# A change to a kernel

A Trainium2 kernel in Tile for eight cores. Each change is traced through the code before it is run; then its result is given, and at the end why.

## The inputs

From the reference program:

~~~python
D_MODEL = 1024
BATCH = 1
SEQ = 2048
DEPTH = 1
D_MIX = D_MODEL
D_POOL = D_MIX // 2
POOL_WINDOWS = (2, 4, 8, 16)
N_POOL_GROUPS = len(POOL_WINDOWS)
POOL_GROUP = D_POOL // N_POOL_GROUPS
D_CONV = D_MIX - D_POOL
CONV_WIDTH = 3
D_PROJ = D_POOL + 3 * D_CONV
N_EXPERTS = 16
N_EXPERT_GROUPS = 4
EXPERTS_PER_GROUP = N_EXPERTS // N_EXPERT_GROUPS
TOP_K = 2
D_EXPERT = D_MODEL // 2
EXPERT_BLOCK = 128
ALPHA = float((2 * DEPTH) ** 0.25)
BETA = float((8 * DEPTH) ** -0.25)
LN_EPS = 1e-5
kernel_name = "hybrid_pool_conv_grouped_moe_deepnorm"
_drawn_inputs = setup_float32
def setup_float32(seed: int = 0) -> dict:
    key = jax.random.key(0)
    ks = jax.random.split(key, 20)
    f32 = jnp.float32
    nrm = lambda k, shape: jax.random.normal(k, shape, f32)
    return {
        "x": nrm(ks[0], (BATCH, SEQ, D_MODEL)),
        "ln_in_g": 1.0 + 0.02 * nrm(ks[1], (D_MODEL,)),
        "ln_in_b": 0.02 * nrm(ks[2], (D_MODEL,)),
        "w_in": nrm(ks[3], (DEPTH, D_MODEL, D_PROJ)) * D_MODEL ** -0.5,
        "pool_w": nrm(ks[4], (DEPTH, N_POOL_GROUPS, POOL_GROUP, POOL_GROUP)) * POOL_GROUP ** -0.5,
        "pool_scale": 1.0 + 0.1 * nrm(ks[5], (DEPTH, D_POOL)),
        "conv_w": nrm(ks[6], (DEPTH, CONV_WIDTH, D_CONV)) * CONV_WIDTH ** -0.5,
        "conv_b": 0.02 * nrm(ks[7], (DEPTH, D_CONV)),
        "w_out": nrm(ks[8], (DEPTH, D_MIX, D_MODEL)) * (D_MIX ** -0.5 * BETA),
        "ln1_g": 1.0 + 0.02 * nrm(ks[9], (DEPTH, D_MODEL)),
        "ln1_b": 0.02 * nrm(ks[10], (DEPTH, D_MODEL)),
        "w_router": nrm(ks[11], (D_MODEL, N_EXPERTS)) * D_MODEL ** -0.5,
        "router_bias": 0.01 * nrm(ks[12], (N_EXPERTS,)),
        "exp_w1": nrm(ks[13], (DEPTH, N_EXPERTS, D_MODEL, D_EXPERT)) * D_MODEL ** -0.5,
        "exp_w3": nrm(ks[14], (DEPTH, N_EXPERTS, D_MODEL, D_EXPERT)) * D_MODEL ** -0.5,
        "exp_w2": nrm(ks[15], (DEPTH, N_EXPERTS, D_EXPERT, D_MODEL)) * (D_EXPERT ** -0.5 * BETA),
        "ln2_g": 1.0 + 0.02 * nrm(ks[16], (DEPTH, D_MODEL)),
        "ln2_b": 0.02 * nrm(ks[17], (DEPTH, D_MODEL)),
    }
def setup_float32(seed=0):
    import zlib
    import numpy as np
    out = dict(_drawn_inputs(seed))
    spreads = {}
    factors = {}
    for name, (base, spread) in spreads.items():
        noise = np.random.default_rng([zlib.crc32(name.encode()), seed]).standard_normal(out[name].shape)
        drawn = base * np.exp(spread * noise) if base else spread * noise
        out[name] = __import__('jax').numpy.asarray(drawn.astype(out[name].dtype))
    for name, factor in factors.items():
        out[name] = (out[name] * factor).astype(out[name].dtype)
    return out
def setup_inputs():
    return {k: jnp.asarray(v).astype(jnp.bfloat16) for k, v in setup_float32(0).items()}
~~~

## The kernel

This version passes the check below.

~~~python
import contextlib
import numpy as np
import concourse.bass as bass
from concourse import mybir
from concourse.replica_groups import get_cc_xor_peer_info
BF = mybir.dt.bfloat16
F32 = mybir.dt.float32
I32 = mybir.dt.int32
ALU = mybir.AluOpType
ACT = mybir.ActivationFunctionType
AX = mybir.AxisListType
G8 = [list(range(8))]
P = 128
D = 1024
T = 256
H = 16
TH = T + H
C = 48
NB = C // 16
SW = 8 * C + 2
NE = 16
DOWN = (4, 5, 0, 1, 2, 3)
ALPHA = float(2 ** 0.25)
EPS = 1e-5
WINS = (2, 4, 8, 16)
RSQRT_MAGIC = 1597463007.0
def input_shard_spec():
    return {}
def core_table():
    tab = np.zeros((8, P, 65), np.float32)
    for c in range(8):
        tab[c, :, 64] = 0.0 if c == 0 else 1.0
        for g, w in enumerate(WINS):
            for i in range(16):
                n = min(i + 1, w) if c == 0 else w
                tab[c, :, g * 16 + i] = 1.0 / n
    return tab
def const_tables():
    ident = np.eye(P, dtype=np.float32)
    su = np.triu(np.ones((P, P), np.float32), 1)
    ones = np.ones((P, P), np.float32)
    iota1 = np.tile(np.arange(1, C + 1, dtype=np.float32), (P, 1))
    tri = np.zeros((4, 4), np.float32)
    for e in range(4):
        for o in range(4):
            tri[e, o] = 1.0 if o < e else 0.0
    tri = np.tile(tri.reshape(1, 16), (P, 1))
    gk = np.tile(np.array([4, 3, 2, 1], np.float32), (P, 1))
    return np.concatenate([ident, su, ones, iota1, tri, gk], axis=1).astype(np.float32)
def kernel(tc, ins, outs):
    nc = tc.nc
    V = nc.vector
    out = outs[0]
    NCON = 3 * P + C + 20
    ctab = nc.inline_tensor(core_table(), name="core_tab")
    ktab = nc.inline_tensor(const_tables(), name="const_tab")
    with contextlib.ExitStack() as st:
        pw = st.enter_context(tc.sbuf_pool(name="wts", bufs=1))
        pc = st.enter_context(tc.sbuf_pool(name="consts", bufs=1))
        pa = st.enter_context(tc.sbuf_pool(name="acts", bufs=1))
        sb3 = st.enter_context(tc.sbuf_pool(name="stage", bufs=3))
        wk = st.enter_context(tc.sbuf_pool(name="work", bufs=2))
        pp = st.enter_context(tc.psum_pool(name="ps", bufs=2))
        x = ins["x"]
        xb = pa.tile([P, 6, D], BF, name="xb", tag="xb")
        xt = xb[:, 0:2]
        xn = xb[:, 2:4]
        xh = xb[:H, 4]
        xnh = xb[:H, 5]
        vec0 = pc.tile([16, P], BF, name="vec0")
        nc.sync.dma_start(out=vec0[0:8, :], in_=ins["ln_in_g"][:].rearrange("(k p) -> k p", p=P))
        nc.sync.dma_start(out=vec0[8:16, :], in_=ins["ln_in_b"][:].rearrange("(k p) -> k p", p=P))
        pid = nc.sync.partition_id()
        con = pc.tile([P, NCON], BF, name="con")
        nc.gpsimd.dma_start(out=con[:], in_=ktab[:, :])
        vecs = pc.tile([36, P], BF, name="vecs")
        row = 0
        for nm, n in (("ln1_g", 8), ("ln1_b", 8), ("pool_scale", 4), ("conv_w", 12), ("conv_b", 4)):
            a = ins[nm]
            if nm == "conv_w":
                src = a[0].rearrange("w (k p) -> (w k) p", p=P)
            else:
                src = a[0].rearrange("(k p) -> k p", p=P)
            nc.gpsimd.dma_start(out=vecs[row:row + n, :], in_=src)
            row += n
        ident = con[:, 0:P]
        su = con[:, P:2 * P]
        ones = con[:, 2 * P:3 * P]
        iota1 = con[:, 3 * P:3 * P + C]
        tri = con[:, 3 * P + C:3 * P + C + 16]
        gk = con[:, 3 * P + C + 16:3 * P + C + 20]
        idf = pc.tile([P, P], F32, name="idf")
        nc.sync.dma_start(out=xh, in_=x[0, bass.ds(((pid + 7) % 8) * T + (T - H), H), :])
        nc.sync.dma_start(out=xt[:, 0, :], in_=x[0, bass.ds(pid * T, P), :])
        nc.sync.dma_start(out=xt[:, 1, :], in_=x[0, bass.ds(pid * T + P, P), :])
        tab = pc.tile([P, 65], F32, name="tab")
        nc.sync.dma_start(out=tab[:], in_=ctab[bass.ds(pid, 1), :, :].rearrange("o p f -> p (o f)"))
        win = pw.tile([P, 8, 2048], BF, name="win", tag="big")
        wsrc = ins["w_in"][0].rearrange("(k p) f -> p k f", p=P)
        poolw = pc.tile([P, 4, P], BF, name="poolw")
        for lo in (0, 1536, 1024, 512):
            nc.sync.dma_start(out=win[:, :, lo:lo + 512], in_=wsrc[:, :, lo:lo + 512])
            if lo == 0:
                nc.sync.dma_start(out=poolw[:], in_=ins["pool_w"][0].rearrange("g c d -> c g d"))
        bc = {}
        def load_bc(nm):
            t_ = pc.tile([P, D], BF, name="bc_" + nm, tag="bc", bufs=3)
            a = ins[nm]
            a = a[:] if nm.startswith("ln_in") else a[0]
            nc.sync.dma_start(out=t_[:], in_=a.partition_broadcast(P))
            bc[nm] = t_
        load_bc("ln_in_g")
        load_bc("ln_in_b")
        wout = pw.tile([P, 8, D], BF, name="wout", tag="wout")
        for lo in (0, 512):
            nc.sync.dma_start(out=wout[:, :, lo:lo + 512], in_=ins["w_out"][0].rearrange("(k p) f -> p k f", p=P)[:, :, lo:lo + 512])
        wr = pc.tile([P, 8, NE], BF, name="wr")
        nc.sync.dma_start(out=wr[:], in_=ins["w_router"].rearrange("(k p) e -> p k e", p=P))
        rb = pc.tile([P, NE], BF, name="rb")
        nc.sync.dma_start(out=rb[:], in_=ins["router_bias"][:].partition_broadcast(P))
        w1 = [pw.tile([P, 8, 512], BF, name=f"w1_{j}") for j in range(2)]
        w3 = [pw.tile([P, 8, 512], BF, name=f"w3_{j}") for j in range(2)]
        w2 = [pw.tile([P, 4, D], BF, name=f"w2_{j}") for j in range(2)]
        load_bc("ln1_g")
        for j in range(2):
            if j == 1:
                load_bc("ln1_b")
            e = pid * 2 + j
            nc.sync.dma_start(out=w1[j][:], in_=ins["exp_w1"][0, bass.ds(e, 1)].rearrange("o (k p) f -> p (o k) f", p=P))
            nc.sync.dma_start(out=w3[j][:], in_=ins["exp_w3"][0, bass.ds(e, 1)].rearrange("o (k p) f -> p (o k) f", p=P))
            nc.sync.dma_start(out=w2[j][:], in_=ins["exp_w2"][0, bass.ds(e, 1)].rearrange("o (k p) f -> p (o k) f", p=P))
        load_bc("ln2_g")
        load_bc("ln2_b")
        one1 = pc.tile([1, P], F32, name="one1")
        V.memset(one1[:], 1.0)
        warm = pc.tile([1, 2], F32, name="warm")
        nc.scalar.activation(warm[:, 0:1], one1[:, 0:1], ACT.Exp)
        V.tensor_copy(idf[:], ident)
        R = [pp.tile([P, 512], F32, name=f"R{i}", tag=f"R{i}", bufs=1) for i in range(4)]
        Q = [pp.tile([P, 512], F32, name=f"Q{i}", tag=f"Q{i}", bufs=1) for i in range(2)]
        cnt = {"R": 0, "Q": 0}
        def nextR(ring=4, base=0):
            key = "R%d%d" % (ring, base)
            cnt[key] = cnt.get(key, 0) + 1
            return R[base + (cnt[key] - 1) % ring]
        def nextQ():
            cnt["Q"] += 1
            return Q[(cnt["Q"] - 1) % 2]
        def rsqrt_steps(rs, var, eps=EPS):
            v = wk.tile([P, 1], F32, name="rv")
            y = wk.tile([P, 1], F32, name="ry")
            a = wk.tile([P, 1], F32, name="ra")
            return (
                lambda: V.tensor_scalar(v[:], var, 256.0, 256.0 * eps, ALU.mult, ALU.add),
                lambda: V.tensor_scalar(y[:].bitcast(I32), v[:].bitcast(I32), -0.5, RSQRT_MAGIC, ALU.mult, ALU.add),
                lambda: V.scalar_tensor_tensor(a[:], y[:], v[:], y[:], ALU.mult, ALU.mult),
                lambda: V.scalar_tensor_tensor(y[:], a[:], -3.0, y[:], ALU.add, ALU.mult),
                lambda: V.scalar_tensor_tensor(a[:], y[:], v[:], y[:], ALU.mult, ALU.mult),
                lambda: V.scalar_tensor_tensor(rs, a[:], -12.0, y[:], ALU.add, ALU.mult),
            )
        def rsqrt(rs, var):
            for step in rsqrt_steps(rs, var):
                step()
        v0T = pc.tile([P, 16], F32, name="v0T")
        vT = pc.tile([P, 36], F32, name="vT")
        hT = pa.tile([P, 8, TH], BF, name="hT")
        hres = [sb3.tile([P, D], F32, name=f"hres{t}", tag="st") for t in range(2)]
        mvi = pc.tile([P, 3, 2], F32, name="mvi")
        rsi = pc.tile([P, 3], F32, name="rsi")
        nmi = pc.tile([P, 3], F32, name="nmi")
        V.memset(mvi[:], 1.0)
        tv0 = pp.tile([P, 16], BF, name="tv0", tag="sm", bufs=2)
        nc.tensor.transpose(tv0[:], vec0[:, :], con[:16, 0:16])
        V.tensor_copy(v0T[:], tv0[:])
        for i in range(18):
            for lo in ((0, 256) if i < 4 else (0,)):
                nc.tensor.matmul(R[i % 4 if i < 4 else 3][:, lo:lo + 256], ident, con[:, 0:256], start=True, stop=True)
        def stats_in(i):
            if i == 1:
                nc.scalar.activation(xnh, xh, ACT.Identity, scale=-1.0 / (32 * D), accum_out=mvi[:H, 1, 0:1])
                nc.scalar.activation(xnh, xh, ACT.Square, scale=1.0 / 32, bias=mvi[:H, 1, 0:1], accum_out=mvi[:H, 1, 1:2])
            else:
                src = xt[:, i // 2, :]
                s6 = wk.tile([P, 2, 6], F32, name="s6")
                for q in range(2):
                    V.bn_stats(s6[:, q, :], src[:, q * 512:(q + 1) * 512])
                V.bn_aggr(mvi[:, i, :], s6[:])
            rsqrt(rsi[:, i:i + 1], mvi[:, i, 1:2])
            V.scalar_tensor_tensor(nmi[:, i:i + 1], mvi[:, i, 0:1], 32.0 if i == 1 else -1.0, rsi[:, i:i + 1], ALU.mult, ALU.mult)
        def norm_in(i):
            src, dst, p, lo = ((xt[:, 0, :], xn[:, 0, :], P, H), (xh, xnh, H, 0), (xt[:, 1, :], xn[:, 1, :], P, H + P))[i]
            if i != 1:
                V.tensor_scalar(dst[:, 0:512], src[:, 0:512], mvi[:p, i, 0:1], rsi[:p, i:i + 1], ALU.subtract, ALU.mult)
            lo_ = 0 if i == 1 else 512
            nc.scalar.activation(dst[:, lo_:D], src[:, lo_:D], ACT.Identity, scale=rsi[:p, i:i + 1], bias=nmi[:p, i:i + 1])
            tp = pp.tile([P, 8, P], BF, name="tp", tag="sm", bufs=2)
            for k in range(8):
                nc.tensor.transpose(tp[:, k, 0:p], dst[:, k * P:(k + 1) * P], con[:p, 0:p])
            if i == 1:
                th_ = wk.tile([P, 8, H], F32, name="th_", bufs=1)
                V.tensor_tensor(th_[:], tp[:, :, 0:H], v0T[:, 0:8].unsqueeze(2).to_broadcast([P, 8, H]), ALU.mult)
                V.tensor_tensor(th_[:], th_[:], v0T[:, 8:16].unsqueeze(2).to_broadcast([P, 8, H]), ALU.add)
                V.tensor_scalar(hT[:, :, 0:H], th_[:], tab[:, 64:65], None, ALU.mult)
                return
            for k in range(8):
                o_ = hT[:, k, lo:lo + p]
                if k % 2 == 0:
                    V.tensor_scalar(o_, tp[:, k, 0:p], v0T[:, k:k + 1], v0T[:, 8 + k:9 + k], ALU.mult, ALU.add)
                else:
                    nc.scalar.activation(o_, tp[:, k, 0:p], ACT.Identity, scale=v0T[:, k:k + 1], bias=v0T[:, 8 + k:9 + k])
        def residual_in(t):
            i = 2 * t
            nc.gpsimd.tensor_scalar(hres[t][:], xt[:, t, :], mvi[:, i, 0:1], rsi[:, i:i + 1], ALU.subtract, ALU.mult)
            nc.gpsimd.tensor_tensor(hres[t][:], hres[t][:], bc["ln_in_g"][:], ALU.mult)
            nc.gpsimd.tensor_tensor(hres[t][:], hres[t][:], bc["ln_in_b"][:], ALU.add)
        stats_in(1)
        stats_in(0)
        norm_in(0)
        norm_in(1)
        stats_in(2)
        norm_in(2)
        tv = pp.tile([P, 36], BF, name="tv", tag="sm", bufs=2)
        nc.tensor.transpose(tv[:], vecs[:, :], con[:36, 0:36])
        V.tensor_copy(vT[:], tv[:])
        vS = [pa.tile([P, TH], F32, name=f"vS{g}") for g in range(4)]
        zS = [pa.tile([P, TH], F32, name=f"zS{g}") for g in range(4)]
        catT = [pa.tile([P, 8, P], BF, name=f"catT{t}") for t in range(2)]
        def span(t):
            return (0, H + P) if t == 0 else (H + P, TH)
        def proj(ct, lo, hi):
            ps = nextR(2, 0 if lo < P else 2)
            for k in range(8):
                nc.tensor.matmul(ps[:, 0:hi - lo], win[:, k, ct * P:(ct + 1) * P], hT[:, k, lo:hi], start=(k == 0), stop=(k == 7))
            return ps
        pls = {}
        def pool_group(t, g):
            lo, hi = span(t)
            ps = proj(g, lo, hi)
            nc.scalar.copy(vS[g][:, lo:hi], ps[:, 0:hi - lo])
            b0 = t * P
            v = vS[g][:, b0:b0 + H + P]
            cur = v
            W = H + P
            for l in range(g + 1):
                sh = 1 << l
                lo_ = 2 * sh - 1
                nx = wk.tile([P, W], F32, name=f"s{l % 2}")
                V.tensor_tensor(nx[:, lo_:W], cur[:, lo_:W], cur[:, lo_ - sh:W - sh], ALU.add)
                cur = nx
            pl = wk.tile([P, P], BF, name="pl", bufs=7)
            V.scalar_tensor_tensor(pl[:], cur[:, H:W], 1.0 / WINS[g], v[:, H:W], ALU.mult, ALU.subtract)
            if t == 0:
                tm = wk.tile([P, H], F32, name="tm")
                V.tensor_tensor(tm[:], cur[:, H:2 * H], tab[:, g * 16:(g + 1) * 16], ALU.mult)
                V.tensor_tensor(pl[:, 0:H], tm[:], v[:, H:2 * H], ALU.subtract)
            pls[t, g] = pl
        def pool_mix(t, g):
            mx = nextR(2, 2 * t)
            nc.tensor.matmul(mx[:, 0:P], poolw[:, g, :], pls[t, g][:], start=True, stop=True)
            nc.scalar.activation(catT[t][:, g, :], mx[:, 0:P], ACT.Identity, scale=vT[:, 16 + g:17 + g])
        def conv_u(t, j):
            lo, hi = span(t)
            pu = proj(12 + j, lo, hi)
            nc.scalar.copy(zS[j][:, lo:hi], pu[:, 0:hi - lo])
        def conv_z(t, j):
            lo, hi = span(t)
            pz = proj(8 + j, lo, hi)
            V.tensor_tensor(zS[j][:, lo:hi], zS[j][:, lo:hi], pz[:, 0:hi - lo], ALU.mult)
        def conv_out(t, j):
            c0 = H + t * P
            z = zS[j]
            y = wk.tile([P, P], F32, name="y")
            nc.scalar.activation(y[:], z[:, c0:c0 + P], ACT.Identity, scale=vT[:, 28 + j:29 + j], bias=vT[:, 32 + j:33 + j])
            V.scalar_tensor_tensor(y[:], z[:, c0 - 1:c0 + P - 1], vT[:, 24 + j:25 + j], y[:], ALU.mult, ALU.add)
            V.scalar_tensor_tensor(y[:], z[:, c0 - 2:c0 + P - 2], vT[:, 20 + j:21 + j], y[:], ALU.mult, ALU.add)
            pb = proj(4 + j, c0, c0 + P)
            V.tensor_tensor(catT[t][:, 4 + j, :], y[:], pb[:, 0:P], ALU.mult)
        def each(f, t):
            for j in range(4):
                f(t, j)
        g32 = pc.tile([P, 8, NE], F32, name="g32")
        nc.gpsimd.tensor_tensor(g32[:], wr[:], vT[:, 0:8].unsqueeze(2).to_broadcast([P, 8, NE]), ALU.mult)
        b1b = pc.tile([P, 8], BF, name="b1b")
        nc.gpsimd.tensor_copy(b1b[:], vT[:, 8:16])
        bwr = pc.tile([1, NE], F32, name="bwr")
        def router_bias():
            pbw = pp.tile([P, NE], F32, name="pbw", tag="sm", bufs=2)
            for k in range(8):
                nc.tensor.matmul(pbw[0:1, :], b1b[:, k:k + 1], wr[:, k, :], start=(k == 0), stop=(k == 7))
            V.tensor_copy(bwr[:], pbw[0:1, :])
        x1 = [pa.tile([P, D], BF, name=f"x1_{t}") for t in range(2)]
        h1 = x1
        gate = [pa.tile([P, NE], F32, name=f"gate{t}") for t in range(2)]
        PA = [[pa.tile([P, 8, C], BF, name=f"PA{t}{j}") for j in range(2)] for t in range(2)]
        CT = [[pa.tile([P, NB, P], BF, name=f"CT{t}{j}") for j in range(2)] for t in range(2)]
        RX = [[None, None], [None, None]]
        rr = [None, None]
        def ln_tail(halves):
            s6 = wk.tile([P, 2, 6], F32, name="s6")
            for hf in range(2):
                V.bn_stats(s6[:, hf, :], halves[hf])
            return ln_scale(s6)
        def ln_scale(s6):
            mv = wk.tile([P, 2], F32, name="mv")
            V.bn_aggr(mv[:], s6[:])
            rs = wk.tile([P, 1], F32, name="rs")
            rsqrt(rs[:], mv[:, 1:2])
            nm = wk.tile([P, 1], F32, name="nm")
            V.scalar_tensor_tensor(nm[:], mv[:, 0:1], -1.0, rs[:], ALU.mult, ALU.mult)
            return mv, rs, nm
        def out_proj(t, hfs=range(2)):
            pms = []
            for hf in hfs:
                pm = nextQ()
                for k in range(8):
                    nc.tensor.matmul(pm[:], catT[t][:, k, :], wout[:, k, hf * 512:(hf + 1) * 512], start=(k == 0), stop=(k == 7))
                pms.append(pm)
            return pms
        s6s = {}
        def ln_1_half(t, hf, pm):
            r = rr[t] = hres[t]
            if hf == 0:
                s6s[t] = wk.tile([P, 2, 6], F32, name="s6l")
            sl = slice(hf * 512, (hf + 1) * 512)
            V.scalar_tensor_tensor(r[:, sl], r[:, sl], ALPHA, pm[:], ALU.mult, ALU.add)
            V.bn_stats(s6s[t][:, hf, :], r[:, sl])
        def ln_1(t):
            r = rr[t]
            mv, rs, nm = ln_scale(s6s[t])
            last = V.tensor_scalar(r[:, 0:512], r[:, 0:512], mv[:, 0:1], rs[:, :], ALU.subtract, ALU.mult)
            nc.scalar.activation(r[:, 512:D], r[:, 512:D], ACT.Identity, scale=rs[:, :], bias=nm[:, :])
            return last
        def ln_1_h1(t):
            nc.gpsimd.tensor_tensor(h1[t][:], rr[t][:], bc["ln1_g"][:], ALU.mult)
            nc.gpsimd.tensor_tensor(h1[t][:], h1[t][:], bc["ln1_b"][:], ALU.add)
        RS = [None, None]
        RK = [None, None]
        nt = pa.tile([1, 6], I32, name="nt")
        nf = pa.tile([1, 6], F32, name="nf")
        over = pc.tile([1, 1], I32, name="over")
        SX = {}
        def route_logits(t):
            x1T = wk.tile([P, 8, P], F32, name="x1T", tag="xo", bufs=1)
            for q in range(2):
                tx = pp.tile([P, 4, P], F32, name="tx", tag="sm", bufs=2)
                for k in range(4):
                    nc.tensor.transpose(tx[:, k, :], rr[t][:, (4 * q + k) * P:(4 * q + k + 1) * P], idf[:])
                if q == 0:
                    V.tensor_copy(x1T[:, 0:4], tx[:])
                else:
                    nc.scalar.copy(x1T[:, 4:8], tx[:])
            plg = pp.tile([P, NE], F32, name="plg", tag="sm", bufs=2)
            for k in range(8):
                nc.tensor.matmul(plg[:], x1T[:, k, :], g32[:, k, :], start=(k == 0), stop=False)
            nc.tensor.matmul(plg[:], one1[:, :], bwr[:, :], start=False, stop=True)
            return plg
        def route_choose(t, plg):
            rt = lambda shape, nm, dt=F32: wk.tile(shape, dt, name=nm, bufs=1)
            mx = rt([P, 1], "mx")
            V.tensor_reduce(mx[:], plg[:], AX.X, ALU.max, negate=True)
            ex = rt([P, NE], "ex")
            sm = rt([P, 1], "smx")
            nc.scalar.activation(ex[:], plg[:], ACT.Exp, bias=mx[:], accum_out=sm[:])
            V.reciprocal(sm[:], sm[:])
            pr = wk.tile([P, NE], F32, name="pr", bufs=2)
            V.tensor_scalar(pr[:], ex[:], sm[:], None, ALU.mult)
            sel = rt([P, NE], "sel")
            V.tensor_tensor(sel[:], pr[:], rb[:], ALU.add)
            s4 = sel[:].rearrange("p (g e) -> p g e", e=4)
            pairs = rt([P, 4, 6], "pairs")
            V.tensor_tensor(pairs[:, :, 0:3], s4[:, :, 0:3], s4[:, :, 1:4], ALU.add)
            V.tensor_tensor(pairs[:, :, 3:5], s4[:, :, 0:2], s4[:, :, 2:4], ALU.add)
            V.tensor_tensor(pairs[:, :, 5:6], s4[:, :, 0:1], s4[:, :, 3:4], ALU.add)
            gs = rt([P, 4], "gs")
            V.tensor_reduce(gs[:], pairs[:], AX.X, ALU.max)
            oth = s4.unsqueeze(2).to_broadcast([P, 4, 4, 4])
            own = s4.unsqueeze(3).to_broadcast([P, 4, 4, 4])
            cmp = rt([P, 4, 4, 4], "cmp")
            V.tensor_tensor(cmp[:], oth, own, ALU.is_gt)
            ceq = rt([P, 4, 4, 4], "ceq")
            V.tensor_tensor(ceq[:], oth, own, ALU.is_equal)
            gm = rt([P, 1], "gm")
            V.tensor_reduce(gm[:], gs[:], AX.X, ALU.max)
            ceqf = ceq[:].rearrange("p g e o -> p g (e o)")
            V.tensor_tensor(ceqf, ceqf, tri.unsqueeze(1).to_broadcast([P, 4, 16]), ALU.mult)
            V.scalar_tensor_tensor(gs[:], gs[:], gm[:], gk, ALU.is_equal, ALU.mult)
            V.tensor_tensor(cmp[:], cmp[:], ceq[:], ALU.add)
            gm2 = rt([P, 1], "gm2")
            V.tensor_reduce(gm2[:], gs[:], AX.X, ALU.max)
            nb = rt([P, 4, 4], "nb")
            V.tensor_reduce(nb[:], cmp[:], AX.X, ALU.add)
            V.tensor_scalar(gs[:], gs[:], gm2[:], None, ALU.is_equal)
            mg = rt([P, 4, 4], "mg")
            V.tensor_scalar(mg[:], nb[:], 2.0, None, ALU.is_lt)
            M = wk.tile([P, NE], BF, name="M", bufs=2)
            V.tensor_tensor(M[:].rearrange("p (g e) -> p g e", e=4), mg[:], gs[:].unsqueeze(2).to_broadcast([P, 4, 4]), ALU.mult)
            RS[t] = pr, M
        def route_rank(t):
            pr, M = RS[t]
            rt = lambda shape, nm, dt=F32: wk.tile(shape, dt, name=nm, bufs=1)
            prk = pp.tile([P, 2, NE], F32, name="prk", tag="sm", bufs=2)
            nc.tensor.matmul(prk[:, 0, :], su, M[:], start=True, stop=True)
            nc.tensor.matmul(prk[:, 1, :], ones, M[:], start=True, stop=True)
            rk = RK[t] = wk.tile([P, NE], BF, name="rk")
            V.scalar_tensor_tensor(rk[:], prk[:, 0, :], 1.0, M[:], ALU.add, ALU.mult)
            rkv = rk[:].rearrange("p (r j) -> p r j", j=2)
            cnv = prk[:, 1, :].rearrange("p (r j) -> p r j", j=2)
            for j in range(2):
                V.tensor_tensor(PA[t][j][:], iota1.unsqueeze(1).to_broadcast([P, 8, C]), rkv[:, :, j].unsqueeze(2).to_broadcast([P, 8, C]), ALU.is_equal)
                SX[t, j] = sb3.tile([P, 8, SW], BF, name=f"SX{t}{j}", tag="st")
                nc.scalar.copy(SX[t, j][:, :, 8 * C:SW], cnv)
            V.tensor_reduce(nf[:, 3 * t + 2:3 * t + 3], prk[0:1, 1, :], AX.X, ALU.max)
            if t == 1:
                V.tensor_tensor(nf[:, 2:3], nf[:, 2:3], nf[:, 5:6], ALU.max)
                V.tensor_scalar(over[:], nf[:, 2:3], -float(C), 0.0, ALU.add, ALU.max)
        def dispatch(t, j, ks):
            for k in ks:
                pd = (nextQ() if (t, j) == (1, 1) else nextR())[:, 0:8 * C]
                nc.tensor.matmul(pd, x1[t][:, k * P:(k + 1) * P], PA[t][j][:].rearrange("p r c -> p (r c)"), start=True, stop=True)
                o_ = SX[t, j][:, :, k * C:(k + 1) * C]
                pv = pd.rearrange("p (r c) -> p r c", c=C)
                if k in ((), (4, 5, 6, 7), (1, 3, 6), (1, 3, 6))[2 * t + j]:
                    V.tensor_copy(o_, pv)
                else:
                    nc.scalar.copy(o_, pv)
        def dispatch_send(t, j):
            if t == 1 and j == 1:
                RX[t][j] = gath[:, 1].rearrange("p r d -> p (r d)")[:, 0:8 * SW].rearrange("p (r f) -> p r f", r=8)
            else:
                RX[t][j] = pa.tile([P, 8, SW], BF, name=f"RX{t}{j}", tag="rx", bufs=3)[:]
            with tc.collective(replica_groups=G8, shared_outs=[RX[t][j]], sems=1) as cc:
                (recv,) = cc.sems
                cc.remote_dma_broadcast_einops(RX[t][j], SX[t, j][:], remote_sem=recv, rearrange="R p S f -> S p R f")
                cc.wait_inc(recv, 16, acquire=[RX[t][j]])
        def combine_weights(t, after=None):
            pr, M = RS[t]
            rt = lambda shape, nm, dt=F32: wk.tile(shape, dt, name=nm, bufs=1)
            pmk = rt([P, NE], "pmk")
            first = V.tensor_tensor(pmk[:], pr[:], M[:], ALU.mult)
            if after is not None:
                nodep(first, after)
            den = rt([P, 1], "den")
            V.tensor_reduce(den[:], pmk[:], AX.X, ALU.add)
            V.reciprocal(den[:], den[:])
            V.tensor_scalar(gate[t][:], pmk[:], den[:], 1.0 / ALPHA, ALU.mult, ALU.mult)
            gv = gate[t][:].rearrange("p (r j) -> p r j", j=2)
            for j in range(2):
                PG = wk.tile([P, NB, 8, 16], BF, name="PG")
                V.tensor_tensor(PG[:].rearrange("p b r a -> p r b a"), PA[t][j][:].rearrange("p r (b a) -> p r b a", a=16), gv[:, :, j].unsqueeze(2).unsqueeze(3).to_broadcast([P, 8, NB, 16]), ALU.mult)
                pt = pp.tile([P, NB, P], BF, name="pt", tag="sm", bufs=2)
                for b in range(NB):
                    nc.tensor.transpose(pt[:, b], PG[:, b].rearrange("p r a -> p (r a)"), ident)
                V.tensor_copy(CT[t][j][:], pt[:])
        each(pool_group, 0)
        each(conv_u, 0)
        each(conv_z, 0)
        residual_in(0)
        each(pool_mix, 0)
        each(conv_out, 0)
        pms0 = out_proj(0)
        for hf in range(2):
            ln_1_half(0, hf, pms0[hf])
        ln_1(0)
        ln_1_h1(0)
        each(pool_group, 1)
        each(conv_u, 1)
        each(conv_z, 1)
        residual_in(1)
        router_bias()
        each(pool_mix, 1)
        each(conv_out, 1)
        gath = pw.tile([P, 2, 8, D], BF, name="gath", tag="big")
        RY = [None, None]
        zero = {}
        for t in range(2):
            RY[t] = (pw.tile([P, 2, NB, D], BF, name="RY0", tag="wout") if t == 0 else
                     pa.tile([P, 2, NB, D], BF, name="RY1", tag="xb"))
        k_ = {v: nc.tensor.to_reg(v) for v in (1, 8, C, SW)}
        rest = (k_[1], k_[1])
        def nodep(inst, on):
            tc.add_manual_dep(inst.ins, on.ins.name, mybir.DependencyInfo(mybir.DependencyClass.NoSync, mybir.DependencyReason.DATA), reason="shape register")
        SR = {}
        def expert_sizes(t):
            V.tensor_reduce(nf[:, 3 * t:3 * t + 2], RX[t][0][0:1, :, 8 * C:SW].rearrange("p r c -> p c r"), AX.X, ALU.max)
            V.tensor_scalar(nt[:, 3 * t:3 * t + 3], nf[:, 3 * t:3 * t + 3], 2.0, float(C), ALU.max, ALU.min)
            _, ns = nc.values_load_multi_w_load_instructions(nt[0:1, 3 * t:3 * t + 3], engines=[mybir.EngineType.PE], min_val=2, max_val=C, skip_runtime_bounds_check_because="clamped to 2..C by the instruction above")
            for j in range(2):
                n = ns[j]
                u = 2 * t + j
                sr = [nc.tensor.shape_register(3 * u + i) for i in range(3)]
                SR[t, j] = sr, nc.tensor.move_shape(sr, [
                    [(k_[1], n), (k_[SW], k_[8]), rest, rest],
                    [(k_[1], n), (k_[C], k_[8]), rest, rest],
                    [(k_[1], (n + 31) // 64 * 510 + 2), rest, rest, rest]])
            sr = nc.tensor.shape_register(12 + t)
            SR[t] = sr, nc.tensor.move_shape([sr], [[(k_[1], (ns[2] + 31) // 64 * 510 + 2), rest, rest, rest]])
        hids = {}
        def expert_up(t, j, hts):
            u = 2 * t + j
            X = RX[t][j]
            sr, ms = SR[t, j]
            if u not in hids:
                hids[u] = wk.tile([P, 4, NB, 8, 16], BF, name="hid")
            hid = hids[u]
            for ht in hts:
                hs = slice(ht * P, (ht + 1) * P)
                p1, p3 = (nextR()[:, 0:8 * C].rearrange("p (r c) -> p r c", c=C) for _ in range(2))
                for pt, w in ((p1, w1), (p3, w3)):
                    for k in range(8):
                        mm = nc.tensor.matmul(pt.shape_from_register(sr[1]), w[j][:, k, hs], X[:, :, k * C:(k + 1) * C].shape_from_register(sr[0]), start=(k == 0), stop=(k == 7))
                        nodep(mm, ms)
                th = wk.tile([P, 8, C], F32, name="th")
                nc.scalar.activation(th[:], p1, ACT.Silu)
                V.tensor_tensor(hid[:, ht].rearrange("p b r a -> p r b a"), th[:].rearrange("p r (b a) -> p r b a", a=16), p3.rearrange("p r (b a) -> p r b a", a=16), ALU.mult)
        SY = {}
        def expert_down(t, j, groups):
            u = 2 * t + j
            hid = hids[u]
            sr, ms = SR[t, j]
            if u not in SY:
                SY[u] = sb3.tile([P, NB, D], BF, name=f"SY{t}{j}", tag="st")
            for g in groups:
                b, hf = g // 2, g % 2
                sl = slice(hf * 512, (hf + 1) * 512)
                py = nextR() if b == 2 else nextQ()
                for k in range(4):
                    lhsT = hid[:, k, b].rearrange("p r a -> p (r a)")
                    if b == 2:
                        mm = nc.tensor.matmul(py[:].shape_from_register(sr[2]), lhsT, w2[j][:, k, sl].shape_from_register(sr[2]), start=(k == 0), stop=(k == 3))
                        nodep(mm, ms)
                    else:
                        nc.tensor.matmul(py[:], lhsT, w2[j][:, k, sl], start=(k == 0), stop=(k == 3))
                (nc.scalar.copy if hf == 0 else V.tensor_copy)(SY[u][:, b, sl], py[:])
        def expert_send(t, j):
            u = 2 * t + j
            dst = RY[t][:, j]
            with tc.collective(replica_groups=G8, shared_outs=[dst], sems=1) as cc:
                (recv,) = cc.sems
                cc.remote_dma_broadcast_einops(dst, SY[u][:], remote_sem=recv, rearrange="R (S a) b c -> S (R a) b c")
                cc.wait_inc(recv, 16, acquire=[dst])
        def overflow(top):
            with tc.If(top > 0, preferred_fallthrough_block=False):
                hh = wk.tile([P, 8, 2, P], BF, name="hh", tag="xo", bufs=1)
                hx = wk.tile([P, 4, 2, P], BF, name="hx", tag="hid")
                fac = wk.tile([P, 2, NE], F32, name="fac", bufs=1)
                for t in range(2):
                    for q in range(2):
                        tx = pp.tile([P, 4, P], BF, name="txh", tag="sm", bufs=2)
                        for k in range(4):
                            nc.tensor.transpose(tx[:, k, :], h1[t][:, (4 * q + k) * P:(4 * q + k + 1) * P], ident)
                        V.tensor_copy(hh[:, 4 * q:4 * q + 4, t, :], tx[:])
                    V.tensor_scalar(fac[:, t, :], RK[t][:], float(C) + 0.5, None, ALU.is_gt)
                    V.tensor_tensor(fac[:, t, :], fac[:, t, :], gate[t][:], ALU.mult)
                wg = gath[:, 0].rearrange("p r d -> p (r d)")
                a1, a3 = (wg[:, lo:lo + 4096].rearrange("p (k f) -> p k f", f=512) for lo in (0, 4096))
                a2 = wg[:, 0:4096].rearrange("p (k f) -> p k f", f=D)
                with tc.For_i(0, NE) as e:
                    nc.sync.dma_start(out=a1, in_=ins["exp_w1"][0, bass.ds(e, 1)].rearrange("o (k p) f -> p (o k) f", p=P))
                    nc.sync.dma_start(out=a3, in_=ins["exp_w3"][0, bass.ds(e, 1)].rearrange("o (k p) f -> p (o k) f", p=P))
                    for ht in range(4):
                        hs = slice(ht * P, (ht + 1) * P)
                        p1, p3 = (nextR()[:, 0:2 * P] for _ in range(2))
                        for pt, w in ((p1, a1), (p3, a3)):
                            for k in range(8):
                                nc.tensor.matmul(pt, w[:, k, hs], hh[:, k].rearrange("p t n -> p (t n)"), start=(k == 0), stop=(k == 7))
                        th = wk.tile([P, 2 * P], F32, name="thx", tag="th")
                        nc.scalar.activation(th[:], p1, ACT.Silu)
                        V.tensor_tensor(hx[:, ht].rearrange("p t n -> p (t n)"), th[:], p3, ALU.mult)
                    nc.sync.dma_start(out=a2, in_=ins["exp_w2"][0, bass.ds(e, 1)].rearrange("o (k p) f -> p (o k) f", p=P))
                    for t in range(2):
                        for hf in range(2):
                            sl = slice(hf * 512, (hf + 1) * 512)
                            py = nextQ()
                            for k in range(4):
                                nc.tensor.matmul(py[:], hx[:, k, t, :], a2[:, k, sl], start=(k == 0), stop=(k == 3))
                            V.scalar_tensor_tensor(h1[t][:, sl], py[:], fac[:, t, bass.ds(e, 1)], h1[t][:, sl], ALU.mult, ALU.add)
        pfs = {}
        def combine(t, js):
            for hf in range(2):
                if (t, hf) not in pfs:
                    pfs[t, hf] = nextR()
                pf = pfs[t, hf]
                if 0 in js:
                    nc.tensor.matmul(pf[:], ident, h1[t][:, hf * 512:(hf + 1) * 512], start=True, stop=False)
                for j in js:
                    for b in (2, 0, 1):
                        y = RY[t][:, j, b, hf * 512:(hf + 1) * 512]
                        if b == 2:
                            mm = nc.tensor.matmul(pf[:].shape_from_register(SR[t][0]), CT[t][j][:, b, :], y.shape_from_register(SR[t][0]), start=False, stop=False)
                            nodep(mm, SR[t][1])
                        else:
                            nc.tensor.matmul(pf[:], CT[t][j][:, b, :], y, start=False, stop=(j == 1 and b == 1))
        def send_to_rank0(cc, recv, dst, src, rows):
            for arm in tc.SwitchCoreId([mybir.EngineType.Pool, mybir.EngineType.SP], n=128):
                r = arm.logical % 8
                if r == 0:
                    n = sum(bin(get_cc_xor_peer_info(arm.logical ^ q, q, node_id_4=arm.node_id_4).peer_dma_mask).count("1") for q in range(1, 8))
                    cc.wait_entry_barrier(synchronizes=[dst])
                    cc.wait_inc(recv, n, acquire=[dst])
                    nc.sync.dma_start(out=rows[:, 0], in_=src)
                    nc.sync.dma_start(out=rows[:, 1:8], in_=dst[:, 1:8])
                else:
                    to = get_cc_xor_peer_info(arm.logical, r, node_id_4=arm.node_id_4)
                    cc.remote_dma(dst[:, r], src, remote_sem=recv, pid=to.peer_pid, routing_id=to.peer_routing_id, dma_engine_mask=to.peer_dma_mask)
        def finish_half(t):
            s6 = wk.tile([P, 2, 6], F32, name="s6")
            for hf in range(2):
                V.bn_stats(s6[:, hf, :], pfs[t, hf][:])
            mv = wk.tile([P, 2], F32, name="mv")
            V.bn_aggr(mv[:], s6[:])
            xo = wk.tile([P, D], BF, name="xo", tag="xo", bufs=1)
            rs = wk.tile([P, 1], F32, name="rs")
            def scaled(hf):
                sl = slice(hf * 512, (hf + 1) * 512)
                V.scalar_tensor_tensor(xo[:, sl], pfs[t, hf][:], mv[:, 0:1], bc["ln2_g"][:, sl], ALU.subtract, ALU.mult)
            steps = rsqrt_steps(rs[:], mv[:, 1:2], EPS / ALPHA ** 2)
            for i, step in enumerate(steps):
                step()
                if i == 0:
                    scaled(0)
            orow = out[0].rearrange("(r t p) f -> t p r f", p=P, t=2)[t]
            parts = (2, 4)[t]
            W = D // parts
            with tc.collective(replica_groups=G8, shared_outs=[gath[:, t]], sems=parts, stream=f"rank0_{t}") as cc:
                for q in range(parts):
                    sl = slice(q * W, (q + 1) * W)
                    if 2 * q == parts:
                        scaled(1)
                    V.scalar_tensor_tensor(xo[:, sl], xo[:, sl], rs[:, :], bc["ln2_b"][:, sl], ALU.mult, ALU.add)
                    send_to_rank0(cc, cc.sems[q], gath[:, t, :, sl], xo[:, sl], orow[:, :, sl])
        with tc.manual_schedule(engines={mybir.EngineType.PE}):
            with tc.manual_schedule(engines={mybir.EngineType.DVE, mybir.EngineType.Pool}):
                route_choose(0, route_logits(0))
                pms1 = out_proj(1, (0,))
                route_rank(0)
                ln_1_half(1, 0, pms1[0])
                pms1 += out_proj(1, (1,))
                ln_1_half(1, 1, pms1[1])
                dispatch(0, 0, range(8))
                dispatch_send(0, 0)
                normed = ln_1(1)
                dispatch(0, 1, range(8))
                dispatch_send(0, 1)
                ln_1_h1(1)
                plg1 = route_logits(1)
                expert_sizes(0)
                route_choose(1, plg1)
            expert_up(0, 0, (0, 1, 2))
            route_rank(1)
            expert_up(0, 0, (3,))
            for q in range(4):
                dispatch(1, 0, (2 * q, 2 * q + 1))
                expert_down(0, 0, (q,))
            dispatch_send(1, 0)
            expert_down(0, 0, (4, 5))
            expert_send(0, 0)
            for q in range(4):
                expert_up(0, 1, (q,))
                dispatch(1, 1, (2 * q, 2 * q + 1))
            dispatch_send(1, 1)
            top = nc.values_load(over[0:1, 0:1], min_val=0, max_val=P - C, skip_runtime_bounds_check_because="a count of at most 128 tokens less C")
            combine_weights(0, normed)
            overflow(top)
            expert_down(0, 1, DOWN)
            expert_sizes(1)
            expert_send(0, 1)
            expert_up(1, 0, range(4))
            combine(0, range(2))
            finish_half(0)
            expert_down(1, 0, DOWN)
            expert_send(1, 0)
            combine_weights(1)
            expert_up(1, 1, range(4))
            expert_down(1, 1, DOWN)
            expert_send(1, 1)
            combine(1, (0,))
            combine(1, (1,))
            finish_half(1)
~~~

## The check

Each version is built for the chip and then run in the instruction-level simulator with its race detector on. The run must end, and the outputs must be finite and agree with the reference within bounds. A version can fail by a data race, a semaphore race, a deadlock, NaN or inf, wrong values, a read of memory that it has not written, or a refusal by the build. The simulator fills memory that was never written with NaN and refuses most reads of bytes that still belong to an earlier tile. Tile gives a tile its slot at its first write; tiles of one tag take their slots in the order in which the code first writes them, while other ready work may be reordered; a deadlock over slots is found when the kernel is built. The race detector takes semaphore waits and drains, with what follows from them, as order. Queue order serves between TensorE's matmuls and transposes, except in the row-tile case below; on another engine it does not order a compute instruction's write after an earlier compute instruction's read, whatever the distance. It also counts as data races, when nothing orders them, two engines on one PSUM bank and 32-partition quadrant, reads included; two matmuls from different row tiles of one tiling mode into one bank and quadrant; and two Pool instructions in which different Q7 cores both read or both write the same 16 partitions, the cores being counted from each operand's start partition. A wait on an engine's compute instruction covers its earlier compute instructions. Most reads of SBUF or PSUM bytes last written under another tensor's name are refused, padding included.

## Change 1, to the kernel above

~~~diff
--- before.py
+++ after.py
@@ -15,11 +15,11 @@
 T = 256
 H = 16
 TH = T + H
-C = 48
+C = 16
 NB = C // 16
 SW = 8 * C + 2
 NE = 16
-DOWN = (4, 5, 0, 1, 2, 3)
+DOWN = (0, 1)
 ALPHA = float(2 ** 0.25)
 EPS = 1e-5
 WINS = (2, 4, 8, 16)
@@ -432,7 +432,7 @@
                 (recv,) = cc.sems
                 cc.remote_dma_broadcast_einops(RX[t][j], SX[t, j][:], remote_sem=recv, rearrange="R p S f -> S p R f")
                 cc.wait_inc(recv, 16, acquire=[RX[t][j]])
-        def combine_weights(t, after=None):
+        def gates(t, after=None):
             pr, M = RS[t]
             rt = lambda shape, nm, dt=F32: wk.tile(shape, dt, name=nm, bufs=1)
             pmk = rt([P, NE], "pmk")
@@ -443,6 +443,7 @@
             V.tensor_reduce(den[:], pmk[:], AX.X, ALU.add)
             V.reciprocal(den[:], den[:])
             V.tensor_scalar(gate[t][:], pmk[:], den[:], 1.0 / ALPHA, ALU.mult, ALU.mult)
+        def combine_weights(t):
             gv = gate[t][:].rearrange("p (r j) -> p r j", j=2)
             for j in range(2):
                 PG = wk.tile([P, NB, 8, 16], BF, name="PG")
@@ -530,13 +531,17 @@
                         nodep(mm, ms)
                     else:
                         nc.tensor.matmul(py[:], lhsT, w2[j][:, k, sl], start=(k == 0), stop=(k == 3))
-                (nc.scalar.copy if hf == 0 else V.tensor_copy)(SY[u][:, b, sl], py[:])
-        def expert_send(t, j):
+                if (t, j) == (1, 1):
+                    for lo, copy in ((0, nc.scalar.copy), (256, V.tensor_copy)):
+                        copy(SY[u][:, b, hf * 512 + lo:hf * 512 + lo + 256], py[:, lo:lo + 256])
+                else:
+                    (nc.scalar.copy if hf == 0 else V.tensor_copy)(SY[u][:, b, sl], py[:])
+        def expert_send(t, j, sl=slice(0, D)):
             u = 2 * t + j
-            dst = RY[t][:, j]
+            dst = RY[t][:, j, :, sl]
             with tc.collective(replica_groups=G8, shared_outs=[dst], sems=1) as cc:
                 (recv,) = cc.sems
-                cc.remote_dma_broadcast_einops(dst, SY[u][:], remote_sem=recv, rearrange="R (S a) b c -> S (R a) b c")
+                cc.remote_dma_broadcast_einops(dst, SY[u][:, :, sl], remote_sem=recv, rearrange="R (S a) b c -> S (R a) b c")
                 cc.wait_inc(recv, 16, acquire=[dst])
         def overflow(top):
             with tc.If(top > 0, preferred_fallthrough_block=False):
@@ -575,21 +580,21 @@
                                 nc.tensor.matmul(py[:], hx[:, k, t, :], a2[:, k, sl], start=(k == 0), stop=(k == 3))
                             V.scalar_tensor_tensor(h1[t][:, sl], py[:], fac[:, t, bass.ds(e, 1)], h1[t][:, sl], ALU.mult, ALU.add)
         pfs = {}
-        def combine(t, js):
-            for hf in range(2):
+        def combine(t, js, hfs=range(2)):
+            for hf in hfs:
                 if (t, hf) not in pfs:
                     pfs[t, hf] = nextR()
                 pf = pfs[t, hf]
                 if 0 in js:
                     nc.tensor.matmul(pf[:], ident, h1[t][:, hf * 512:(hf + 1) * 512], start=True, stop=False)
                 for j in js:
-                    for b in (2, 0, 1):
+                    for b in (0,):
                         y = RY[t][:, j, b, hf * 512:(hf + 1) * 512]
                         if b == 2:
                             mm = nc.tensor.matmul(pf[:].shape_from_register(SR[t][0]), CT[t][j][:, b, :], y.shape_from_register(SR[t][0]), start=False, stop=False)
                             nodep(mm, SR[t][1])
                         else:
-                            nc.tensor.matmul(pf[:], CT[t][j][:, b, :], y, start=False, stop=(j == 1 and b == 1))
+                            nc.tensor.matmul(pf[:], CT[t][j][:, b, :], y, start=False, stop=(j == 1 and b == 0))
         def send_to_rank0(cc, recv, dst, src, rows):
             for arm in tc.SwitchCoreId([mybir.EngineType.Pool, mybir.EngineType.SP], n=128):
                 r = arm.logical % 8
@@ -612,10 +617,10 @@
             rs = wk.tile([P, 1], F32, name="rs")
             def scaled(hf):
                 sl = slice(hf * 512, (hf + 1) * 512)
-                V.scalar_tensor_tensor(xo[:, sl], pfs[t, hf][:], mv[:, 0:1], bc["ln2_g"][:, sl], ALU.subtract, ALU.mult)
+                return V.scalar_tensor_tensor(xo[:, sl], pfs[t, hf][:], mv[:, 0:1], bc["ln2_g"][:, sl], ALU.subtract, ALU.mult)
             steps = rsqrt_steps(rs[:], mv[:, 1:2], EPS / ALPHA ** 2)
             for i, step in enumerate(steps):
-                step()
+                last = step()
                 if i == 0:
                     scaled(0)
             orow = out[0].rearrange("(r t p) f -> t p r f", p=P, t=2)[t]
@@ -625,8 +630,8 @@
                 for q in range(parts):
                     sl = slice(q * W, (q + 1) * W)
                     if 2 * q == parts:
-                        scaled(1)
-                    V.scalar_tensor_tensor(xo[:, sl], xo[:, sl], rs[:, :], bc["ln2_b"][:, sl], ALU.mult, ALU.add)
+                        nodep(scaled(1), last)
+                    last = V.scalar_tensor_tensor(xo[:, sl], xo[:, sl], rs[:, :], bc["ln2_b"][:, sl], ALU.mult, ALU.add)
                     send_to_rank0(cc, cc.sems[q], gath[:, t, :, sl], xo[:, sl], orow[:, :, sl])
         with tc.manual_schedule(engines={mybir.EngineType.PE}):
             with tc.manual_schedule(engines={mybir.EngineType.DVE, mybir.EngineType.Pool}):
@@ -645,21 +650,22 @@
                 plg1 = route_logits(1)
                 expert_sizes(0)
                 route_choose(1, plg1)
+            gates(0, normed)
             expert_up(0, 0, (0, 1, 2))
             route_rank(1)
             expert_up(0, 0, (3,))
+            gates(1)
             for q in range(4):
                 dispatch(1, 0, (2 * q, 2 * q + 1))
-                expert_down(0, 0, (q,))
+                if q < 2: expert_down(0, 0, (q,))
             dispatch_send(1, 0)
-            expert_down(0, 0, (4, 5))
             expert_send(0, 0)
             for q in range(4):
                 expert_up(0, 1, (q,))
                 dispatch(1, 1, (2 * q, 2 * q + 1))
             dispatch_send(1, 1)
             top = nc.values_load(over[0:1, 0:1], min_val=0, max_val=P - C, skip_runtime_bounds_check_because="a count of at most 128 tokens less C")
-            combine_weights(0, normed)
+            combine_weights(0)
             overflow(top)
             expert_down(0, 1, DOWN)
             expert_sizes(1)
@@ -671,8 +677,11 @@
             expert_send(1, 0)
             combine_weights(1)
             expert_up(1, 1, range(4))
-            expert_down(1, 1, DOWN)
-            expert_send(1, 1)
-            combine(1, (0,))
+            combine(1, (0,), (0,))
+            expert_down(1, 1, (0,))
+            expert_send(1, 1, slice(0, 512))
+            expert_down(1, 1, (1,))
+            expert_send(1, 1, slice(512, D))
+            combine(1, (0,), (1,))
             combine(1, (1,))
             finish_half(1)
~~~

### Trace

1. The hunks in order.
- `C = 16`: NB = 1, SW = 8·16+2 = 130, `DOWN = (0, 1)`. This resizes con, PA, CT, SX, RX, hid, SY, RY and the shape-register counts.
- `combine_weights` is split into `gates` (tags pmk, den; buffer gate) and the PG/CT part.
- `expert_down` (1,1): each Q bank is copied in two parts, by ScalarE and VectorE.
- `expert_send` takes a column slice of SY and RY.
- `combine` takes `hfs`; b runs over (0,) only; stop is at j=1, b=0.
- `finish_half`: `scaled` returns its instruction, and a NoSync edge orders it.
- Schedule: `gates` calls are moved early; `expert_down(0,0)` runs only in q = 0, 1; the tail is (1,1) in halves, with one half of `combine(1,(0,))` before them and the other after.

2. Shapes with C = 16. `iota1` covers con columns 384..399, `tri` 400..415, `gk` 416..419; NCON = 384+16+20 = 420, which matches the concatenation 128·3+16+16+4. PA is [P,8,16], so dispatch gives `pd` 128 columns, and `SX[:, :, k*C:(k+1)*C]` for k = 0, 3, 7 is columns 0..15, 48..63, 112..127. The counts sit in 128..129 through `8 * C:SW`. RX[1][1] takes 8·130 = 1040 of the 8192 elements of gath[:,1]. All fit, and tile sizes shrink.

3. Shape registers: `k_` holds 1, 8, 16, 130, all distinct. n is clamped to 2..16. `sr[0]` steps (1,n),(130,8) over X, and `sr[1]` steps (1,n),(16,8) over the PSUM view. The third shape evaluates to (n+31)//64·510+2 = 2 for every legal n; with NB = 1 no `b == 2` branch runs, so that shape and SR[t][0] are set but never used. How the builder treats a constant expression there is not in the lines.

4. Are the columns of p1 beyond n unwritten? The warm-up matmuls for i = 0..3 write `lo` 0 and 256 of R[0..3], so every column holds finite data. Columns that nobody occupies meet zero rows of CT, so finite stale values contribute 0.

5. Capacity. 128 tokens with two experts each over 16 experts average 16 per expert, so some expert exceeds 16 in practically every tile. `over = max(nf - 16, 0)` is then positive and `tc.If(top > 0)` is taken, where with C = 48 it probably was not. The bound `max_val=P - C` = 112 equals 128−16. So the overflow body must now be correct in execution.

6. Does overflow read unwritten memory? It reads `gate[t]` for t = 0 and 1, `RK[t]`, `h1[t]`. Before the change gate[1] came from `combine_weights(1)`, after overflow. Now `gates(1)` follows `expert_up(0, 0, (3,))` and runs before it, so `V.tensor_scalar(gate[t][:], ...)` has written both. RK[0] and RK[1] share tag rk with bufs 2, both live. hh is filled for both t and both q before the loop.

7. Slots in overflow. hx uses tag hid, bufs 2: first writes are u0, u1, hx, u2, u3. u0 ends with `expert_down(0,0,(1,))`, so hx gets its slot; u1 stays until `expert_down(0,1)`; u2 then gets one of the two. The slot is max(1024, 2048) B. thx in tag th is 1024 B beside 512 B. hh in tag xo follows x1T(1), whose last reader is `route_logits(1)`. No cycle appears.

8. Overflow arithmetic. `fac = (rk > 16.5) * gate`, with rk 1-based, so ranks 1..16 match `iota1` and 17 upward go here: each assignment is counted once. Column e of fac is 2r+j, the same order as the expert weights. gate carries 1/ALPHA, and finish_half uses EPS/ALPHA², so h1 + y/ALPHA is the intended form. h1 is bf16 and a token takes at most two nonzero additions, so the rounding resembles that of the bf16 h1 already used.

9. Overflow memory order. `a2` overlays `a1` in gath[:,0]; its DMA writes after the 4·8 matmuls read a1, an overlap within one tile that Tile tracks, and the loop's back edge is a full barrier. RX[1][1] lies in gath[:,1], disjoint. Do dispatches read an altered x1 (= h1)? `dispatch(1,1)` precedes overflow in code and the VectorE write waits for those reads. Peers' writes into gath[:,0] come through the collective with `shared_outs=[gath[:, t]]`, so its entry follows overflow's use of the tile.

10. gates: pmk and den have bufs 1; call 0 then call 1 reuse them after the readers finish. RS[1] is set by `route_choose(1, plg1)` before either call; pr and M have bufs 2. The NoSync edge from `normed` points to an earlier VectorE instruction.

11. Tag st, bufs 3: hres0, hres1, SX00, SX01, SX10, SX11, SY00, SY01, SY10, SY11. At `route_rank(1)`, SX10 and SX11 take two slots; hres1 and the sent SX00, SX01 leave the third for SY00. SY01 follows after `dispatch_send(1,0)`. SY11 is freed after both half sends.

12. The split copy. For (1,1), `nc.scalar.copy` reads py[:,0:256] and `V.tensor_copy` reads py[:,256:512]: one bank, all quadrants, two engines. The Trainium skill's PSUM page says such reads collide even on disjoint columns. Does anything order them? Both go through the same Q tile, and Tile serializes a same-bank pair of two engines within a tensor, so a semaphore stands between them.

13. Half sends. dst is RY[1][:,1,:,0:512], then 512:1024; source [P,1,512]; (S a) = 8·16 = 128. Each collective has its own recv waited to 16, with acquire on its own half. `combine(1,(1,))` reads b = 0 for hf 0 and 1, both covered.

14. The moved combine. `combine(1,(0,),(0,))` takes one R bank with start=True; `expert_down(1,1)` uses only Q; `combine(1,(0,),(1,))` takes the next R bank. `combine(1,(1,))` adds into both and stops at j=1, b=0. No other start clears those banks. CT[1][0] comes from `combine_weights(1)`, called earlier.

15. Cross-core wait: PE now waits for RY[1][:,0] ahead of `expert_down(1,1)`. That data needs the peers' `expert_down(1,0)`, which precedes this wait on every PE, so no circle forms.

16. finish_half: at parts = 2, q = 1, and parts = 4, q = 2, `nodep(scaled(1), last)` points to an earlier VectorE instruction, already in that order.

17. Weighing: no fault was found. The riskiest new access is the overflow body's read of gate[1], closed by `gates(1)` ahead of `overflow(top)`; next is the two-engine read of one Q bank, closed by Tile's bank tracking. What remains open is the builder's view of the constant shape and overflow's rounding. The forecast is a pass.

Verdict before the run: it passes the check (chance of passing: 77 in 100).

### Result

The version passed the check.

## Why change 1 passed

A near version read memory that it had not written, or went out of bounds:

~~~text
concourse.bass_interp.WorkerFailure: Worker process crashed during simulation: 1 (exit code 1), 2 (exit code 1), 3 (exit code 1), 4 (exit code 1), 5 (exit code 1), 6 (exit code 1), 7 (exit code 1), 8 (exit code 1)
Worker 1 raised RuntimeError: Attempt to read data for sbuf tensor gate1_328 (id: 67) accessed memory that's uninitialized
(The other workers' errors are in this exception's `raised`, and on stderr.)
~~~

From that version to this one (the hunks that bear on the fault; 5 others are left out):

~~~diff
--- before.py
+++ after.py
@@ -433,5 +433,5 @@
                 cc.remote_dma_broadcast_einops(RX[t][j], SX[t, j][:], remote_sem=recv, rearrange="R p S f -> S p R f")
                 cc.wait_inc(recv, 16, acquire=[RX[t][j]])
-        def combine_weights(t, after=None):
+        def gates(t, after=None):
             pr, M = RS[t]
             rt = lambda shape, nm, dt=F32: wk.tile(shape, dt, name=nm, bufs=1)
@@ -444,4 +444,5 @@
             V.reciprocal(den[:], den[:])
             V.tensor_scalar(gate[t][:], pmk[:], den[:], 1.0 / ALPHA, ALU.mult, ALU.mult)
+        def combine_weights(t):
             gv = gate[t][:].rearrange("p (r j) -> p r j", j=2)
             for j in range(2):
@@ -646,7 +651,9 @@
                 expert_sizes(0)
                 route_choose(1, plg1)
+            gates(0, normed)
             expert_up(0, 0, (0, 1, 2))
             route_rank(1)
             expert_up(0, 0, (3,))
+            gates(1)
             for q in range(4):
                 dispatch(1, 0, (2 * q, 2 * q + 1))
@@ -659,5 +666,5 @@
             dispatch_send(1, 1)
             top = nc.values_load(over[0:1, 0:1], min_val=0, max_val=P - C, skip_runtime_bounds_check_because="a count of at most 128 tokens less C")
-            combine_weights(0, normed)
+            combine_weights(0)
             overflow(top)
             expert_down(0, 1, DOWN)
~~~

The place most easily broken is `overflow(top)`. With `C = 16` an expert with more than 16 tokens in a tile makes `over` positive, so the body under `tc.If(top > 0, ...)` executes. For both t it runs `V.tensor_tensor(fac[:, t, :], fac[:, t, :], gate[t][:], ALU.mult)`.

In the near version the gate was computed inside `combine_weights`. `combine_weights(0, normed)` stood before `overflow(top)`, but `combine_weights(1)` came after it, so nothing had written `gate[1]`. Its message names exactly that buffer: `sbuf tensor gate1_328` "accessed memory that's uninitialized". The failure itself shows that the branch was taken there.

This version splits out `gates` and calls `gates(1)` after `expert_up(0, 0, (3,))`, ahead of `overflow(top)`. Its `V.tensor_scalar(gate[t][:], pmk[:], den[:], 1.0 / ALPHA, ALU.mult, ALU.mult)` writes the whole tile first, and its inputs `RS[1]` are set by `route_choose(1, plg1)` earlier still. The rule, a write before the first read in code order, comes from the code and the message.

The passing kernel with C = 48 had the same late `combine_weights(1)`; likely no expert passed 48 tokens, so its body was skipped (count not run).

On a chip. No chip run of this version is shown, and a pass in the simulator leaves that open.

The trace in hindsight. Step 6 decided it: both gates are written before overflow, `gates(1)` being the writer. Step 5 supplied why that matters, the branch being taken at C = 16.

Step 4 speaks of p1, which like p3 comes from `nextR()`, and the warm-up matmuls do fill every column of R[0..3]; the Q banks have no warm-up, but `expert_down` writes them whole before it copies them out.

Step 3 left the builder's handling of the constant shape open, and step 17 the rounding of overflow; the pass settles both for the simulator. Step 12 rested on Tile's same-bank ordering, which the pass agrees with.

To carry over. When a capacity constant shrinks so that a rarely taken runtime branch now executes, list every tile the branch reads and check that each is written earlier in the code, for every tile index it loops over.
